# A change to a kernel

A Trainium2 kernel in Tile. Each change is traced through the code before it is run; then its result is given, and at the end why.

## The inputs

From the reference program:

~~~python
D_MODEL = 1024
BATCH = 1
SEQ = 1024
DEPTH = 1
DEC_BATCH = 8
DEC_SEQ = 4
PAST_LEN = 8192
PAGE_SIZE = 128
MIX_WIDTH = D_MODEL
HGRN_WIDTH = MIX_WIDTH // 2
RET_WIDTH = MIX_WIDTH - HGRN_WIDTH
HGRN_HEADS = 4
HGRN_HEAD_DIM = HGRN_WIDTH // HGRN_HEADS
RET_HEADS = 4
RET_HEAD_DIM = RET_WIDTH // RET_HEADS
IN_SIZES = [HGRN_WIDTH] * 4 + [RET_WIDTH] * 4
IN_COLS = sum(IN_SIZES)
D_FF = ((8 * D_MODEL // 3 + 255) // 256) * 256
CHUNK = 64
ROPE_BASE = 10000.0
DEEPNORM_ALPHA = (2.0 * DEPTH) ** 0.25
DEEPNORM_BETA = (8.0 * DEPTH) ** -0.25
EPS = 1e-5
kernel_name = "hymba_hgrn2_retnet_deepnorm_step"
F32 = jnp.float32
_first_inputs = setup_inputs
_narrow_inputs = setup_inputs
~~~

The reference program's inputs, by name, type and shape:

~~~text
x_prompt: float32 [1, 1024, 1024]
x_sample: float32 [8, 4, 1024]
state_hgrn: float32 [1, 8, 4, 128, 128]
state_ret: float32 [1, 8, 4, 128, 128]
w_in: float32 [1, 1024, 4096]
lb_logits: float32 [2, 512]
hgrn_norm_g: float32 [1, 4, 128]
ret_norm_g: float32 [1, 4, 128]
w_out: float32 [1, 1024, 1024]
ln1_g: float32 [1, 1024]
ln1_b: float32 [1, 1024]
w_gate: float32 [1, 1024, 2816]
w_up: float32 [1, 1024, 2816]
w_down: float32 [1, 2816, 1024]
ln2_g: float32 [1, 1024]
ln2_b: float32 [1, 1024]
~~~

## The kernel

This version passes the check below.

~~~python
from collections import deque
from contextlib import ExitStack
import numpy as np
import concourse.bass as bass
import concourse.tile as tile
from concourse import mybir
F32 = mybir.dt.float32
F32R = mybir.dt.float32r
I32 = mybir.dt.int32
U8 = mybir.dt.uint8
AF = mybir.ActivationFunctionType
ALU = mybir.AluOpType
P = 128
D = 1024
KT = D // P
NP = 1024
NS = 8
TS = 4
ND = NS * TS
T = NP + ND
C = 128
NCH = NP // C
H = 4
FF = 2816
NF = FF // P
CW = 352
NC3 = T // CW
PAST = 8192
RR = 1.1
RA = 1.5
RO = 1.4
RF = 1.0
RB = 1.5
CQ = T // 4
CHB = [(i * CQ, CQ) for i in range(4)]
NQ = 4
CBM = CW
RING = 8
W2 = (6, 5)
GO = [4, 5, 6, 7, 0, 1, 2, 3]
SG = (1, 3, 5, 7)
TV = (6, 7)
HK = KT // 2
HP = 500
TP = 2
TA = (2, 5)
LG = (0, 1, 3, 4, 6, 7)
ALPHA = 2.0 ** 0.25
EPS = 1e-5
MAGIC = float(0x5F3759DF)
LEVELS = [1, 2, 4, 8, 16, 32, 64]
SMALL = LEVELS[:5]
B32 = 32
GAM = [1.0 - 2.0 ** (-5 - h) for h in range(H)]
_CI = {}
def _consts():
    parts = ([], [])
    off = [0, 0]
    def put(name, a):
        a = np.asarray(a, np.float64).reshape(P, -1)
        g = 0 if name in ("ident", "mean", "one") else 1
        _CI[name] = (g, off[g], a.shape[1])
        off[g] += a.shape[1]
        parts[g].append(a)
    put("ident", np.eye(P))
    put("eye", np.tile(np.eye(B32), (P // B32, 1)))
    put("mean", np.full((P, P), 1.0 / D))
    j = np.arange(P)[:, None]
    i = np.arange(P)[None, :]
    put("dm", np.stack([(i >= j) * g ** (-(j + 1.0)) for g in GAM], 1))
    put("ku", np.stack([g ** (127.0 - np.arange(P)) for g in GAM], 1))
    c = np.ones((P, 2 * H, 9))
    for h, g in enumerate(GAM):
        c[:, H + h, :8] = (g ** (np.arange(P) + 1.0))[:, None]
    put("oc", c)
    put("oc2", c * c / P)
    t = np.arange(ND)
    put("crs", np.broadcast_to(np.stack([g ** (t % TS + 1.0) for g in GAM])[None], (P, H, ND)))
    js, is_ = t[:, None], t[None, :]
    dms = np.zeros((P, H, ND))
    for h, g in enumerate(GAM):
        dms[:ND, h] = ((js // TS == is_ // TS) & (is_ >= js)) * g ** np.maximum(is_ - js, 0.0)
    put("dms", dms)
    us = np.ones((P, H))
    for h, g in enumerate(GAM):
        us[:ND, h] = g ** (TS - 1.0 - t % TS)
    put("us", us)
    ms = np.zeros((P, NS))
    for p in range(96):
        ms[p, (p % ND) // TS] = 1.0
    put("ms", ms)
    put("one", np.ones((P, 1)))
    cst, csm = [np.concatenate(x, 1).astype(np.float32) for x in parts]
    masks = np.zeros((P, len(SMALL), 16), np.float32)
    for l, m in enumerate(SMALL):
        idx = [x for x in range(B32) if x & m]
        for q, x in enumerate(idx):
            for y in range(P):
                z = y % B32
                if not (z & m) and z // (2 * m) == x // (2 * m):
                    masks[y, l, q] = 1
    pos = np.concatenate([np.arange(NP), PAST + np.arange(ND) % TS]).astype(np.float32)
    half = P // 2
    inv = np.power(10000.0, (-np.arange(half, dtype=np.float32) / np.float32(half)).astype(np.float64)).astype(np.float32)
    ang = (pos[None, :] * inv[:, None]).astype(np.float32).astype(np.float64)
    cs = np.stack([np.concatenate([np.cos(ang)] * 2, 0), np.concatenate([-np.sin(ang), np.sin(ang)], 0)], 1)
    return cst, csm, masks.reshape(P, -1), cs.astype(np.float32)
_CST, _CSM, _MASKS, _CS = _consts()
def body(tc, ctx, a):
    nc = tc.nc
    V, S, G, PE = nc.vector, nc.scalar, nc.gpsimd, nc.tensor
    mul, add, sub = ALU.mult, ALU.add, ALU.subtract
    AX = mybir.AxisListType.X
    const = ctx.enter_context(tc.tile_pool(name="const", bufs=1))
    big = ctx.enter_context(tc.tile_pool(name="big", bufs=1))
    tmp = ctx.enter_context(tc.tile_pool(name="tmp", bufs=1))
    wp = ctx.enter_context(tc.tile_pool(name="wp", bufs=1))
    psb = {}
    def pj():
        return psb["p"].tile([P, 512], F32, tag="pj", name="pj", bufs=psb["pj"])
    def mx():
        return psb["p"].tile([P, 512], F32, tag="mx", name="mx", bufs=8 - psb["pj"])
    X = big.tile([P, 2, KT, T], F32R, name="X")
    cst = const.tile([P, a["cst"].shape[1]], F32, name="cst")
    par = const.tile([P, 2 * H + 4 * KT], F32, name="par")
    lbt = const.tile([P, 2, H], F32, name="lbt")
    dram = ctx.enter_context(tc.tile_pool(name="dram", bufs=1, space=bass.MemoryType.DRAM))
    xc = dram.tile([KT, P, T], F32, name="xc")
    wc = dram.tile([KT, P, D], F32, name="wc")
    csts = [cst]
    def K_(name):
        g, o, n = _CI[name]
        return csts[g][:, o:o + n]
    ident = K_("ident")
    gh = par[:, 0:2 * H]
    l1g, l1b, l2g, l2b = [par[:, 2 * H + i * KT:2 * H + (i + 1) * KT] for i in range(4)]
    side = deque()
    done = set()
    credit = [0.0]
    def step():
        while side:
            try:
                next(side[0][1])
                return True
            except StopIteration:
                done.add(side.popleft()[0])
        return False
    def drain(key):
        while key not in done and any(k == key for k, _ in side):
            step()
    def tick(rate):
        credit[0] += rate
        while credit[0] >= 1.0:
            credit[0] -= 1.0
            if not step():
                credit[0] = 0.0
    def split(hi, lo, src, eng=None):
        S.copy(hi, src)
        (eng or V).tensor_tensor(lo, src, hi.bitcast(F32), op=sub)
    def ring():
        return [wp.tile([P, HK * P], F32R, tag=t, name=t, bufs=RING) for t in ("bh", "bl")]
    def load_raw(src, shape=(P, KT, P)):
        raw = wp.tile(list(shape), F32, tag="wr", name="wr", bufs=3)
        nc.sync.dma_start(raw, src)
        return raw
    def block(src, eng=None, dst=None):
        hi, lo = dst or [t.rearrange("p (k n) -> p k n", n=src.shape[2]) for t in ring()]
        split(hi, lo, src, eng or G)
        return hi, lo
    def load_w(src, shape=(P, KT, P), eng=None, cen=False, keep=None, dst=None):
        raw = load_raw(src, shape)
        if cen:
            flat = raw.rearrange("p k n -> p (k n)")
            mn = tmp.tile([P, 1], F32, tag="mn", name="mn", bufs=2)
            V.tensor_reduce(mn, flat, axis=AX, op=add)
            V.tensor_scalar(mn, mn, -1.0 / D, None, op0=mul)
            V.tensor_scalar(flat, flat, mn, None, op0=add)
        if keep is not None:
            keep.append(raw)
        h = shape[1] // 2
        return [block(raw[:, i * h:i * h + h], eng[i] if isinstance(eng, tuple) else eng, dst and dst[i]) for i in range(2)]
    def newton(dst, var, y, t):
        V.tensor_scalar(y.bitcast(I32), var.bitcast(I32), -0.5, MAGIC, op0=mul, op1=add)
        for it in range(3):
            V.tensor_tensor(t, var, y, op=mul)
            V.scalar_tensor_tensor(t, t, -0.5, y, op0=mul, op1=mul)
            V.scalar_tensor_tensor(dst if it == 2 else y, t, 1.5, y, op0=add, op1=mul)
    def group(out, ls, rs, rate):
        n = len(ls) * 3
        i = 0
        for (lh, ll), (rh, rl) in zip(ls, rs):
            for l, r in ((lh, rh), (lh, rl), (ll, rh)):
                PE.matmul(out, l, r, start=(i == 0), stop=(i == n - 1))
                i += 1
            if i == n // 2:
                tick(rate)
        tick(rate)
    def wk(w):
        return [(hi[:, k], lo[:, k]) for hi, lo in w for k in range(hi.shape[1])]
    def xk(c0, n):
        return [(X[:, 0, k, c0:c0 + n], X[:, 1, k, c0:c0 + n]) for k in range(KT)]
    with ExitStack() as ctxA:
        psb["p"] = ctxA.enter_context(tc.tile_pool(name="psa", bufs=1, space=bass.MemoryType.PSUM))
        psb["pj"] = 3
        pa = ctxA.enter_context(tc.tile_pool(name="pa", bufs=1))
        def slot(tag, bufs, shape=(P, T), dt=F32):
            return pa.tile(list(shape), dt, tag=tag, name=tag, bufs=bufs)
        q0, k0 = slot("q", 2), slot("k", 2)
        cs = [slot("f", 2) for _ in range(2)]
        xr = [slot(f"M{k}", 1) for k in range(KT)]
        w0 = wp.tile([P, KT, P], F32, tag="wr", name="wr", bufs=3)
        w0b = []
        xs = pa.tile([P, KT, ND], F32, name="xs")
        masks = pa.tile([P, len(SMALL), 16], U8, name="masks")
        csts.append(pa.tile([P, a["csm"].shape[1]], F32, name="csm"))
        for i in range(2):
            ks = slice(4 * i, 4 * i + 4)
            nc.sync.dma_start(w0[:, ks], a["w_in"][4 * H][:, ks])
            w0b.append(block(w0[:, ks], V))
            for k in range(4 * i, 4 * i + 4):
                nc.sync.dma_start(xr[k][:, 0:CW], a["xT"][k, :, 0:CW])
                split(X[:, 0, k, 0:CW], X[:, 1, k, 0:CW], xr[k][:, 0:CW])
        pre = {4 * H: w0b, 5 * H: load_w(a["w_in"][5 * H], eng=V)}
        for c in range(1, NC3):
            sl = slice(c * CW, (c + 1) * CW)
            for k in range(KT):
                nc.sync.dma_start(xr[k][:, sl], a["xT"][k, :, sl])
                split(X[:, 0, k, sl], X[:, 1, k, sl], xr[k][:, sl])
                if c == NC3 - 1:
                    G.tensor_copy(xs[:, k], xr[k][:, NP:T])
            cl = slice(0, CW) if c == 1 else slice(CW, T)
            for i in range(2):
                nc.sync.dma_start(cs[i][:, cl], a["cs"][:, i, cl])
        nc.sync.dma_start(cst, a["cst"])
        nc.sync.dma_start(csts[1], a["csm"])
        nc.sync.dma_start(par, a["par"])
        lraw = pa.tile([P, 2, H], F32, name="lraw")
        nc.sync.dma_start(lraw, a["lb"])
        mraw = pa.tile([P, CBM], F32, tag="sg", name="sg", bufs=3)[:, :len(SMALL) * 16]
        nc.sync.dma_start(mraw, a["masks"])
        V.tensor_copy(masks.rearrange("p l n -> p (l n)"), mraw)
        mxl = pa.tile([P, H], F32, name="mxl")
        V.tensor_tensor(mxl, lraw[:, 0], lraw[:, 1], op=ALU.max)
        V.tensor_tensor(lraw, lraw, mxl.unsqueeze(1).to_broadcast([P, 2, H]), op=sub)
        S.activation(lraw, lraw, AF.Exp)
        V.tensor_tensor(mxl, lraw[:, 0], lraw[:, 1], op=add)
        V.reciprocal(mxl, mxl)
        V.tensor_tensor(lbt[:, 0], lraw[:, 0], mxl, op=mul)
        V.tensor_scalar(lbt[:, 1], lbt[:, 0], -1.0, 1.0, op0=mul, op1=add)
        rate = [RR]
        def proj(mt, chunks=[(c * CW, CW) for c in range(NC3)]):
            w = pre.pop(mt) if mt in pre else load_w(a["w_in"][mt])
            for c0, n in chunks:
                out = pj()[:, :n]
                group(out, wk(w), xk(c0, n), rate[0])
                yield slice(c0, c0 + n), out
        def sigt(n=CW):
            return pa.tile([P, CBM], F32, tag="sg", name="sg", bufs=3)[:, :n]
        vt = {}
        def proj_v(g, pair):
            raws = []
            ws = [load_w(a["w_v"][g * 2 + pair, kh], (P, 4, 256), eng=V if g and not pair else None, keep=raws) for kh in range(2)]
            v0, v1 = slot("v", 3, (P, NCH, P)), slot("v", 3, (P, NCH, P))
            vs = pa.tile([ND, 256], F32, tag="vs", name="vs", bufs=1)
            vst = pa.tile([96, 256], F32R, tag="vst", name="vst", bufs=1)
            bank = pj()
            for i in range(2):
                for b in range(4):
                    k = b if i == 0 else 4 + b
                    PE.matmul(bank[ND * b:ND * b + ND, :256], xs[:, k], raws[k // 4][:, k % 4], start=(i == 0), stop=(i == 1))
            S.copy(vs, bank[:ND, :256])
            for b in range(1, 4):
                V.tensor_tensor(vs, vs, bank[ND * b:ND * b + ND, :256], op=add)
            wv = [x for w in ws for x in wk(w)]
            for w in range(NCH):
                if w % 2 == 0:
                    bank = pj()
                out = bank[:, (w % 2) * 256:(w % 2) * 256 + 256]
                group(out, xk(w * C, C), wv, rate[0] * 0.72)
                if w % 2 == 1:
                    b4 = bank.rearrange("p (w h d) -> p w h d", w=2, h=2)
                    for hh, v in enumerate((v0, v1)):
                        S.copy(v[:, w - 1:w + 1], b4[:, :, hh])
            S.copy(vst[0:ND], vs)
            S.copy(vst[2 * ND:3 * ND], vs)
            V.tensor_tensor(vst[ND:2 * ND], vs, vst[0:ND].bitcast(F32), op=sub)
            for hh, v in enumerate((v0, v1)):
                vt[g, 2 * pair + hh] = (v, vs[:, hh * P:(hh + 1) * P], vst[:, hh * P:(hh + 1) * P])
        qf = {}
        def proj_hqf(h):
            q, k, f = slot("q", 2), slot("k", 2), slot("f", 2)
            for sl, out in proj(h):
                sg = sigt()
                S.activation(sg, out, AF.Sigmoid)
                V.tensor_tensor(q[:, sl], out, sg, op=mul)
            for sl, out in proj(H + h):
                sg = sigt()
                S.activation(sg, out, AF.Sigmoid)
                V.tensor_scalar(f[:, sl], sg, lbt[:, 1, h:h + 1], lbt[:, 0, h:h + 1], op0=mul, op1=add)
                sg = sigt()
                S.activation(sg, out, AF.Sigmoid, scale=-1.0)
                V.tensor_scalar(k[:, sl], sg, lbt[:, 1, h:h + 1], None, op0=mul)
            qf[0, h] = (q, k, f)
        def proj_rqk(h):
            q, k = (q0, k0) if h == 0 else (slot("q", 2), slot("k", 2))
            gens = [(proj(4 * H + h), q, 1.0), (proj(5 * H + h), k, P ** -0.5)]
            for gen, dst, sc in gens * NC3 if h == 0 else [x for x in gens for _ in range(NC3)]:
                sl, out = next(gen)
                sw = sigt()
                S.activation(sw[0:64], out[64:128], AF.Copy, scale=sc)
                S.activation(sw[64:128], out[0:64], AF.Copy, scale=sc)
                t1 = pa.tile([P, CW], F32, tag="t1", name="t1", bufs=2)
                V.scalar_tensor_tensor(t1, out, sc, cs[0][:, sl], op0=mul, op1=mul)
                G.tensor_tensor(sw, sw, cs[1][:, sl], op=mul)
                V.tensor_tensor(dst[:, sl], t1, sw, op=add)
            qf[1, h] = (q, k, None)
        M = {}
        def xmean():
            for c in range(NC3):
                sl = slice(c * CW, (c + 1) * CW)
                zs = pa.tile([P, CW], F32, tag="zs", name="zs", bufs=1)
                for k in range(1, KT):
                    G.tensor_tensor(zs, xr[0][:, sl] if k == 1 else zs, xr[k][:, sl], op=add)
                    if k % 2:
                        yield
                for _ in range(3):
                    yield
                mu = mx()[:, :CW]
                PE.matmul(mu, K_("mean"), zs, start=True, stop=True)
                yield
                for k in range(KT):
                    V.tensor_tensor(xr[k][:, sl], xr[k][:, sl], mu, op=sub)
                    nc.sync.dma_start(xc[k, :, sl], xr[k][:, sl])
                    if k % 2:
                        yield
        def wmean(k):
            wrow = load_raw(a["w_or"][k].rearrange("p (k n) -> p k n", n=P)).rearrange("p k n -> p (k n)")
            mn = tmp.tile([P, 1], F32, tag="mn", name="mn", bufs=2)
            V.tensor_reduce(mn, wrow, axis=AX, op=add)
            V.tensor_scalar(mn, mn, -1.0 / D, None, op0=mul)
            S.activation(wrow, wrow, AF.Identity, bias=mn)
            nc.sync.dma_start(wc[k], wrow)
        def msplit(gi, sl):
            split(X[:, 0, gi, sl], X[:, 1, gi, sl], M[gi // H, gi % H][:, sl], G if gi in SG else V)
        def gate(g, h):
            drain((g, h))
            m = M[g, h]
            last = (g, h) == (0, H - 1)
            for sl, out in proj((3 if g == 0 else 7) * H + h, *[CHB] * last):
                sg = sigt(sl.stop - sl.start)
                S.activation(sg, out, AF.Sigmoid)
                V.tensor_tensor(sg, out, sg, op=mul)
                V.tensor_tensor(m[:, sl], m[:, sl], sg, op=mul)
                if last:
                    for gi in GO:
                        msplit(gi, sl)
        hat = []
        qm = []
        def hgrn_scores(q, k, f, ats):
            if not hat:
                hat.append(slot("at", 1, (P, NCH, C)))
                G.memset(hat[0], 0.0)
            at = hat[0]
            ain = slot("ain", 1, (P, NCH, B32))
            eye = K_("eye")
            for l, m in enumerate([0] + LEVELS):
                for hf in range(2):
                    c4 = range(4 * hf, 4 * hf + 4)
                    h4 = slice(4 * hf, 4 * hf + 4)
                    smp = hf == 1 and m < TS
                    a_ps = mx()
                    if m <= 16:
                        w = 16 if m else B32
                        def cols(t, o):
                            r = t[:, o:o + B32]
                            return r.rearrange("p (b t m) -> p b t m", t=2, m=m)[:, :, 1] if m else r
                        def into(p0, o):
                            r = a_ps[p0:p0 + B32, o:o + w]
                            return r.rearrange("p (b m) -> p b m", m=m) if m else r
                        for c in c4:
                            for b in range(4):
                                o = c * C + b * B32
                                PE.matmul(into(B32 * b, (c % 4) * w), k[:, o:o + B32], cols(q, o), start=True, stop=True)
                        if smp:
                            PE.matmul(into(0, 4 * w), k[:, NP:T], cols(q, NP), start=True, stop=True)
                    elif m == 32:
                        for c in c4:
                            for b in (0, 2):
                                o = c * C + b * B32
                                PE.matmul(a_ps[B32 * b:B32 * b + B32, (c % 4) * B32:(c % 4 + 1) * B32],
                                          k[:, o:o + B32], q[:, o + B32:o + 2 * B32], start=True, stop=True)
                    else:
                        for c in c4:
                            o = c * C
                            PE.matmul(a_ps[0:64, (c % 4) * 64:(c % 4 + 1) * 64], k[:, o:o + 64], q[:, o + 64:o + C], start=True, stop=True)
                    c0, c1 = hf * (NP // 2), (T if smp else (hf + 1) * (NP // 2))
                    if m == 0:
                        V.tensor_tensor(q[:, c0:c1], q[:, c0:c1], f[:, c0:c1], op=mul)
                        V.tensor_tensor(ain[:, h4], a_ps[:, 0:4 * B32].rearrange("p (c i) -> p c i", c=4),
                                        eye.unsqueeze(1).to_broadcast([P, 4, B32]), op=mul)
                        if smp:
                            V.tensor_tensor(ats, a_ps[:ND, 4 * B32:5 * B32], eye[:ND], op=mul)
                        yield
                        continue
                    qv, kv, fv = [t[:, c0:c1].rearrange("p (b t m) -> p b t m", t=2, m=m) for t in (q, k, f)]
                    n2 = (c1 - c0) // (2 * m)
                    V.tensor_tensor(qv[:, :, 1], qv[:, :, 1], fv[:, :, 0, 0:1].to_broadcast([P, n2, m]), op=mul)
                    V.tensor_tensor(kv[:, :, 0], kv[:, :, 0], fv[:, :, 1, 0:1].to_broadcast([P, n2, m]), op=mul)
                    V.tensor_tensor(fv[:, :, 0, 0], fv[:, :, 0, 0], fv[:, :, 1, 0], op=mul)
                    if m <= 16:
                        mk = masks[:, l - 1].rearrange("p (b m) -> p b m", m=m)
                        V.copy_predicated(
                            ain[:, h4].rearrange("p c (b t m) -> p c b t m", t=2, m=m)[:, :, :, 1],
                            mk.unsqueeze(1).to_broadcast([P, 4, 16 // m, m]),
                            a_ps[:, 0:64].rearrange("p (c b m) -> p c b m", c=4, m=m))
                        if smp:
                            V.copy_predicated(ats.rearrange("p (b t m) -> p b t m", t=2, m=m)[:, :, 1], mk[:ND],
                                              a_ps[:ND, 64:80].rearrange("p (b m) -> p b m", m=m))
                    elif m == 32:
                        for b in (0, 2):
                            r = slice(B32 * b, B32 * b + B32)
                            S.copy(at[r, h4, B32 * (b + 1):B32 * (b + 2)], a_ps[r, 0:4 * B32].rearrange("p (c i) -> p c i", c=4))
                    else:
                        S.copy(at[0:64, h4, 64:C], a_ps[0:64, 0:256].rearrange("p (c i) -> p c i", c=4))
                    yield
            for b in range(4):
                r = slice(B32 * b, B32 * b + B32)
                (S.copy if b % 2 else V.tensor_copy)(at[r, :, r], ain[r])
            return at
        def ret_scores(h, q, k, ats, qs):
            at = slot("at", 1, (P, NCH, C))
            dm = K_("dm").rearrange("p (h i) -> p h i", h=H)[:, h]
            for b in range(2):
                a_ps = mx()
                for c in range(4):
                    cc = slice((4 * b + c) * C, (4 * b + c + 1) * C)
                    PE.matmul(a_ps[:, c * C:(c + 1) * C], k[:, cc], q[:, cc], start=True, stop=True)
                V.tensor_tensor(at[:, 4 * b:4 * b + 4], a_ps.rearrange("p (c i) -> p c i", c=4),
                                dm.unsqueeze(1).to_broadcast([P, 4, C]), op=mul)
                yield
            s_ps = mx()
            PE.matmul(s_ps[:ND, :ND], k[:, NP:T], q[:, NP:T], start=True, stop=True)
            V.tensor_tensor(ats, s_ps[:ND, :ND], K_("dms").rearrange("p (h i) -> p h i", h=H)[:ND, h], op=mul)
            G.tensor_tensor(qs, q[:, NP:T], K_("crs").rearrange("p (h i) -> p h i", h=H)[:, h], op=mul)
            return at
        def mixer(g, h):
            q, k, f = qf.pop((g, h))
            gi = g * H + h
            ss = slot("ss", 1, (P, NS, P))
            nc.sync.dma_start(ss, a["st"][g][0, :, h].rearrange("s d e -> d s e"))
            ats = pa.tile([ND, ND], F32, tag="ats", name="ats", bufs=1)
            vb = []
            if g == 0:
                at = yield from hgrn_scores(q, k, f, ats)
                qs = q[:, NP:T]
            else:
                qs = pa.tile([P, ND], F32, tag="qs", name="qs", bufs=1)
                at = yield from ret_scores(h, q, k, ats, qs)
            v, vs, vst = vt.pop((g, h))
            for b in range(2):
                vb.append(pa.tile([96, 4, P], F32R, tag="vb", name="vb", bufs=2))
                G.tensor_tensor(vb[b], vst.bitcast(F32).unsqueeze(1).to_broadcast([96, 4, P]),
                                K_("ms")[:96, 4 * b:4 * b + 4].unsqueeze(2).to_broadcast([96, 4, P]), op=mul)
            if not qm:
                qm.append(pa.tile([P, NS // 2, 2, ND], F32, tag="qm", name="qm", bufs=1))
                G.memset(qm[0], 0.0)
            for u in range(2):
                G.tensor_copy(qm[0][:, :, u, TS * u:TS * u + TS], qs.rearrange("p (j u r) -> p j u r", u=2, r=TS)[:, :, u])
            tk = slot("tk", 1, (P, NCH, P))
            for b in range(2):
                t_ps = mx()
                for c in range(4):
                    PE.transpose(t_ps[:, c * C:(c + 1) * C], k[:, (4 * b + c) * C:(4 * b + c + 1) * C], ident)
                S.activation(tk[:, 4 * b:4 * b + 4], t_ps.rearrange("p (c d) -> p c d", c=4), AF.Copy,
                             scale=1.0 if g == 0 else K_("ku")[:, h:h + 1])
                yield
            s_ps = mx()
            PE.transpose(s_ps[:ND, :P], k[:, NP:T], ident)
            ks = pa.tile([ND, P], F32, tag="ks", name="ks", bufs=1)
            kst = pa.tile([96, P], F32R, tag="kst", name="kst", bufs=1)
            S.activation(ks, s_ps[:ND, :P], AF.Copy, scale=1.0 if g == 0 else K_("us")[:ND, h:h + 1])
            S.copy(kst[0:ND], ks)
            S.copy(kst[ND:2 * ND], ks)
            V.tensor_tensor(kst[2 * ND:3 * ND], ks, kst[0:ND].bitcast(F32), op=sub)
            st = slot("S", 1, (P, NCH, P))
            for b in range(2):
                d_ps = mx()
                for c in range(4):
                    PE.matmul(d_ps[:, c * P:(c + 1) * P], tk[:, 4 * b + c], v[:, 4 * b + c], start=True, stop=True)
                for c in range(4):
                    cc = 4 * b + c
                    if cc == 0:
                        V.tensor_copy(st[:, 0], d_ps[:, 0:P])
                    else:
                        dec = f[:, cc * C:cc * C + 1] if g == 0 else float(GAM[h] ** C)
                        V.scalar_tensor_tensor(st[:, cc], st[:, cc - 1], dec, d_ps[:, c * P:(c + 1) * P], op0=mul, op1=add)
                yield
            nc.sync.dma_start(a["so"][g][0, 0, h], st[:, NCH - 1])
            os_ps = mx()
            for u in range(2):
                for j in range(4):
                    PE.matmul(os_ps[ND * j:ND * j + ND, :P], qm[0][:, j, u], ss[:, 2 * j + u], start=(u == 0), stop=False)
            for j in range(4):
                PE.matmul(os_ps[ND * j:ND * j + 2 * TS, :P], ats[:, 2 * TS * j:2 * TS * j + 2 * TS], vs, start=False, stop=True)
            ot = slot("tk", 1, (P, NCH, P))
            ots = pa.tile([P, P], F32, tag="ots", name="ots", bufs=1)
            sq = pa.tile([P, NCH + 1], F32, tag="sq", name="sq", bufs=2)
            S.activation(ots, os_ps[:, :P], AF.Square)
            V.tensor_reduce(sq[:, NCH:NCH + 1], ots, axis=AX, op=add)
            yield
            o_ps = []
            for b in range(2):
                o = mx()
                o_ps.append(o)
                for c in range(4):
                    cc = 4 * b + c
                    PE.matmul(o[:, c * P:(c + 1) * P], at[:, cc], v[:, cc], start=True, stop=(cc == 0))
                    if cc:
                        PE.matmul(o[:, c * P:(c + 1) * P], q[:, cc * C:(cc + 1) * C], st[:, cc - 1], start=False, stop=True)
                S.activation(ot[:, 4 * b:4 * b + 4], o.rearrange("p (c d) -> p c d", c=4), AF.Square)
                V.tensor_reduce(sq[:, 4 * b:4 * b + 4], ot[:, 4 * b:4 * b + 4], axis=AX, op=add)
                yield
            V.tensor_tensor(sq, sq, K_("oc2").rearrange("p (h c) -> p h c", c=9)[:, gi], op=mul)
            V.tensor_scalar(sq, sq, EPS, None, op0=add)
            rs = pa.tile([P, NCH + 1], F32, tag="rs", name="rs", bufs=2)
            ny, nt = [pa.tile([P, NCH + 1], F32, tag=t, name=t, bufs=1) for t in ("ny", "nt")]
            newton(rs, sq, ny, nt)
            if g == 1:
                V.tensor_tensor(rs, rs, K_("oc").rearrange("p (h c) -> p h c", c=9)[:, gi], op=mul)
            for b in range(2):
                V.tensor_tensor(ot[:, 4 * b:4 * b + 4], o_ps[b].rearrange("p (c d) -> p c d", c=4),
                                rs[:, 4 * b:4 * b + 4].unsqueeze(2).to_broadcast([P, 4, P]), op=mul)
            V.tensor_scalar(ots, os_ps[:, :P], rs[:, NCH:NCH + 1], None, op0=mul)
            for b in range(2):
                d_ps = mx()
                PE.matmul(d_ps, kst, vb[b].rearrange("p s e -> p (s e)"), start=True, stop=True)
                if g == 0:
                    for s in range(4):
                        s4 = 4 * b + s
                        V.scalar_tensor_tensor(ss[:, s4], ss[:, s4], f[:, NP + TS * s4:NP + TS * s4 + 1],
                                               d_ps[:, s * P:(s + 1) * P], op0=mul, op1=add)
                else:
                    V.scalar_tensor_tensor(ss[:, 4 * b:4 * b + 4], ss[:, 4 * b:4 * b + 4], float(GAM[h] ** TS),
                                           d_ps.rearrange("p (s e) -> p s e", s=4), op0=mul, op1=add)
                yield
            nc.sync.dma_start(a["sso"][g][0, :, h].rearrange("s d e -> d s e"), ss)
            yield
            m = slot(f"M{gi}", 1)
            M[g, h] = m
            gsc = gh[:, gi:gi + 1]
            for b in range(2):
                t_ps = mx()
                for c in range(4):
                    PE.transpose(t_ps[:, c * C:(c + 1) * C], ot[:, 4 * b + c], ident)
                S.activation(m[:, 4 * b * C:(4 * b + 4) * C], t_ps, AF.Copy, scale=gsc)
                yield
            t_ps = mx()
            PE.transpose(t_ps[:, :P], ots, ident)
            S.activation(m[:, NP:T].rearrange("p (j r) -> p j r", j=4), t_ps[:, :P].rearrange("p (j n) -> p j n", j=4)[:, :, :2 * TS],
                         AF.Copy, scale=gsc)
        def mix(g, h):
            rate[0] = RR if g else RA
            side.append(((g, h), mixer(g, h)))
        side.append(("xc", xmean()))
        proj_rqk(0)
        proj_v(1, 0)
        mix(1, 0)
        proj_rqk(1)
        mix(1, 1)
        proj_rqk(2)
        proj_v(1, 1)
        mix(1, 2)
        proj_rqk(3)
        mix(1, 3)
        proj_hqf(0)
        proj_v(0, 0)
        mix(0, 0)
        proj_hqf(1)
        mix(0, 1)
        gate(1, 0)
        proj_hqf(2)
        proj_v(0, 1)
        mix(0, 2)
        gate(1, 1)
        wmean(0)
        wmean(1)
        proj_hqf(3)
        mix(0, 3)
        wmean(2)
        wmean(3)
        gate(1, 2)
        wmean(4)
        wmean(5)
        gate(1, 3)
        wmean(6)
        wmean(7)
        gate(0, 0)
        gate(0, 1)
        gate(0, 2)
        wo = {}
        def w_out(m):
            wo[m] = load_w(wc[:, :, m * P:(m + 1) * P].rearrange("k p n -> p k n"))
        gate(0, 3)
        for m in range(2):
            w_out(m)
    with ExitStack() as ctxB:
        psb["p"] = ctxB.enter_context(tc.tile_pool(name="psb", bufs=1, space=bass.MemoryType.PSUM, reuse_waits="tile"))
        psb["pj"] = 4
        pb = ctxB.enter_context(tc.tile_pool(name="pb", bufs=1, reuse_waits="tile"))
        Y = pb.tile([P, KT, T], F32, name="Y")
        XB = pb.tile([P, 2, 3, HK, T // 2], F32R, name="XB")
        def tt(tag, n=CQ, bufs=2):
            return pb.tile([P, CQ], F32, tag=tag, name=tag, bufs=bufs)[:, :n]
        def ut():
            return tt("u", bufs=6)
        def qs_(q):
            return slice(q * CQ, (q + 1) * CQ)
        def windows(n):
            return list(range(0, n - P, P)) + [n - P]
        def spread(rs, n):
            rb = mx()[:, :n]
            for j, o in enumerate(windows(n)):
                PE.matmul(rb[:, P * j:min(P * j + P, n)], rs[:, j:j + 1].to_broadcast([P, P]), ident[:, P * j - o:P], start=True, stop=True)
            return rb
        def rstd(parts, n):
            offs = windows(n)
            nw = len(offs)
            vp = mx()
            for j, o in enumerate(offs):
                for i, s2 in enumerate(parts):
                    PE.matmul(vp[:, j:j + 1], s2[:, o:o + P], K_("one"), start=(i == 0), stop=(i == len(parts) - 1))
            var, t = [vp[:, 8 * i:8 * i + nw] for i in (1, 2)]
            y = tmp.tile([P, 4], F32, tag="ny4", name="ny4", bufs=2)[:, :nw]
            rs = tmp.tile([P, 4], F32, tag="rs3", name="rs3", bufs=2)[:, :nw]
            with tc.high_priority(offset=HP):
                V.tensor_scalar(var, vp[:, :nw], 1.0 / D, EPS, op0=mul, op1=add)
                newton(rs, var, y, t)
            return rs
        def norm(q, g, b, final, w1=3, w2=3):
            n, sl = CQ, qs_(q)
            yield
            s2 = tt("s2")
            for m in range(KT):
                q2 = mx()[:, :n] if m else s2
                S.activation(q2, Y[:, m, sl], AF.Square)
                if m:
                    V.tensor_tensor(s2, s2, q2, op=add)
                if m % 2:
                    yield
            for _ in range(w1):
                yield
            rs = rstd([s2], n)
            for _ in range(w2):
                yield
            rb = spread(rs, n)
            for m in range(KT):
                y = Y[:, m, sl]
                V.tensor_tensor(y, y, rb, op=mul)
                if m in TA:
                    V.tensor_scalar(y, y, g[:, m:m + 1], b[:, m:m + 1], op0=mul, op1=add)
                else:
                    S.activation(y, y, AF.Identity, bias=b[:, m:m + 1], scale=g[:, m:m + 1])
                if final:
                    nc.sync.dma_start(a["yT"][m, :, sl], y)
                else:
                    split(X[:, 0, m, sl], X[:, 1, m, sl], y, G if m in LG else V)
                if m % 2 and m < KT - 1:
                    yield
        zm = {}
        def total(q):
            zm[q] = ut()
            for m in range(1, KT):
                G.tensor_tensor(zm[q], Y[:, 0, qs_(q)] if m == 1 else zm[q], Y[:, m, qs_(q)], op=add)
                yield
        def center(q, mc):
            for m in range(KT):
                y = Y[:, m, qs_(q)]
                G.tensor_tensor(y, y, mc, op=sub)
                yield
        def norm_tail(q, parts, g, b):
            sl = qs_(q)
            rb = spread(rstd(parts, CQ), CQ)
            for m in range(KT):
                y = Y[:, m, sl]
                V.tensor_tensor(y, y, rb, op=mul)
                if m not in TV:
                    S.activation(y, y, AF.Identity, bias=b[:, m:m + 1], scale=g[:, m:m + 1])
                else:
                    V.tensor_scalar(y, y, g[:, m:m + 1], b[:, m:m + 1], op0=mul, op1=add)
                nc.sync.dma_start(a["yT"][m, :, sl], y)
        BX = {"B11": (0, 0), "B21": (1, 0), "B22": (1, 1), "T1": (0, 1)}
        def btile(n, pr, k):
            if n in BX:
                i, j = BX[n]
                return [X[:, hl, HK * i + k, qs_(2 * pr + j)] for hl in range(2)]
            return [XB[:, hl, int(n[1]) - 2, k, pr * CQ:(pr + 1) * CQ] for hl in range(2)]
        def tokens(n, pr):
            return [btile(n, pr, k) for k in range(HK)]
        def combine(pr):
            s0, s1 = qs_(2 * pr), qs_(2 * pr + 1)
            yield
            for k in range(HK):
                t3, t2, t4 = [mx()[:, :CQ] for _ in range(3)]
                V.tensor_tensor(t3, Y[:, HK + k, s1], Y[:, k, s1], op=sub)
                V.tensor_tensor(t2, t3, Y[:, k, s0], op=add)
                split(*btile("T3", pr, k), t3)
                yield
                V.tensor_tensor(t4, Y[:, HK + k, s0], t2, op=sub)
                split(*btile("T2", pr, k), t2)
                split(*btile("T4", pr, k), t4)
                yield
        def combine1(pr):
            for k in range(HK):
                t1 = mx()[:, :CQ]
                V.tensor_tensor(t1, Y[:, k, qs_(2 * pr + 1)], Y[:, k, qs_(2 * pr)], op=sub)
                split(*btile("T1", pr, k), t1)
                yield
        def blocks(src, c, eng=None):
            E = eng or G
            w1, w2 = load_raw(src[c]), load_raw(src[c + 1])
            a11, a12, a21, a22 = w1[:, :HK], w1[:, HK:], w2[:, :HK], w2[:, HK:]
            out = {"A11": block(a11, eng)}
            f1 = pb.tile([P, HK, P], F32, tag="s1", name="s1", bufs=1)
            E.tensor_tensor(f1, a21, a22, op=add)
            E.tensor_tensor(a21, a11, a21, op=sub)
            E.tensor_tensor(a11, f1, a11, op=sub)
            out["S2"] = block(a11, eng)
            out["S3"] = block(a21, eng)
            out["S1"] = block(f1, eng)
            out["A12"] = block(a12, eng)
            E.tensor_tensor(a12, a12, a11, op=sub)
            out["A22"] = block(a22, eng)
            out["S4"] = block(a12, eng)
            return out
        def unit(w, prs, fin, rate):
            X_, Y_, Q_, Z_, u = {}, {}, {}, {}, {}
            near = (X_, Y_, Q_, Z_) if len(prs) == 1 else (X_, Y_)
            def product(wn, xn, bank, first):
                for pr in prs:
                    if first:
                        bank[pr] = (pj if any(bank is n for n in near) else mx)()[:, :CQ]
                    hi, lo = w[wn]
                    rs = tokens(xn, pr)
                    n = 0
                    for k in range(HK):
                        for l, r in ((hi, 0), (hi, 1), (lo, 0)):
                            PE.matmul(bank[pr], l[:, k], rs[k][r], start=(first and n == 0), stop=(n == 3 * HK - 1), skip_group_check=not first)
                            n += 1
                    yield pr
                    tick(rate)
            for pr in product("A11", "B11", X_, True):
                u[pr] = ut()
                with tc.high_priority(offset=HP):
                    S.copy(u[pr], X_[pr])
            for pr in product("S2", "T2", Y_, True):
                with tc.high_priority(offset=HP):
                    V.tensor_tensor(u[pr], Y_[pr], u[pr], op=add)
            v = {}
            for pr in product("S3", "T3", Q_, True):
                v[pr] = ut()
                with tc.high_priority(offset=HP):
                    V.tensor_tensor(v[pr], Q_[pr], u[pr], op=add)
            for pr in product("S1", "T1", Z_, True):
                with tc.high_priority(offset=HP):
                    fin(1, 1, pr, Z_[pr], v[pr])
            for pr in product("A12", "B21", X_, False):
                with tc.high_priority(offset=HP):
                    fin(0, 0, pr, X_[pr], None)
            for pr in product("A22", "T4", Q_, False):
                with tc.high_priority(offset=HP):
                    fin(1, 0, pr, Q_[pr], u[pr])
            for pr in product("S4", "B22", Z_, False):
                with tc.high_priority(offset=HP):
                    fin(0, 1, pr, Z_[pr], u[pr])
        def hid(dt):
            return pb.tile([P, CQ], dt, tag="h", name="h", bufs=16)
        def gate_fin(h):
            def fin(i, j, pr, ps, u):
                g = h[i, 2 * pr + j] = hid(F32)
                if u is not None:
                    V.tensor_tensor(g, ps, u, op=add)
                S.activation(g, ps if u is None else g, AF.Silu)
            return fin
        def up_fin(h):
            def fin(i, j, pr, ps, u):
                g, f = h[i, 2 * pr + j], ut()
                if u is None:
                    V.tensor_tensor(f, ps, g, op=mul)
                else:
                    V.tensor_tensor(f, ps, u, op=add)
                    V.tensor_tensor(f, f, g, op=mul)
                h[i, 2 * pr + j] = hi, lo = hid(F32R), hid(F32R)
                split(hi, lo, f)
            return fin
        def gu(i, wg, wu, q, h, rate):
            po = []
            for w in (wg, wu):
                out = pj()[:, :CQ]
                group(out, wk(w), xk(q * CQ, CQ), rate)
                po.append(out)
            sg = ut()
            h[i, q] = hi, lo = hid(F32R), hid(F32R)
            with tc.high_priority(offset=HP):
                S.activation(sg, po[0], AF.Silu)
                V.tensor_tensor(sg, sg, po[1], op=mul)
                split(hi, lo, sg)
        def down(wd, h, qs, first, rate, squares=None, banks=(pj, mx)):
            for j in (1, 0):
                for q in qs:
                    for mm in range(HK):
                        m = HK * j + mm
                        out = banks[mm % len(banks)]()[:, :CQ]
                        n = 0
                        for i in range(2):
                            hi, lo = wd[i][j]
                            for w, x in ((hi, 0), (hi, 1), (lo, 0)):
                                PE.matmul(out, w[:, mm], h[i, q][x], start=(n == 0), stop=(n == 5))
                                n += 1
                        y = Y[:, m, qs_(q)]
                        with tc.high_priority(offset=HP):
                            if first:
                                V.scalar_tensor_tensor(y, y, ALPHA, out, op0=mul, op1=add)
                            else:
                                V.tensor_tensor(y, y, out, op=add)
                            if squares is not None:
                                squares(m, y)
                        tick(rate)
        def xload(q, m):
            nc.sync.dma_start(Y[:, m, qs_(q)], xc[m, :, qs_(q)])
        def oproj(pr):
            qs = (2 * pr, 2 * pr + 1)
            for i, m in enumerate(list(range(KT))[::1 - 2 * pr]):
                if m not in wo:
                    w_out(m)
                    wo.pop(m - 2 if pr == 0 else m + 2, None)
                for q in qs:
                    out = pj()[:, :CQ]
                    group(out, wk(wo[m]), xk(q * CQ, CQ), RO)
                    y = Y[:, m, qs_(q)]
                    V.scalar_tensor_tensor(y, y, ALPHA, out, op0=mul, op1=add)
                    if pr == 0:
                        xload(q + 2, m)
            for q in qs:
                side.append((("n1", q), norm(q, l1g, l1b, False)))
            side.append((("cb", pr), combine(pr)))
        for q in range(2):
            for m in range(KT):
                xload(q, m)
        for pr in range(2):
            oproj(pr)
        def wdown(p, **kw):
            return [load_w(a["w_down"][2 * p + i].rearrange("p (k n) -> p k n", n=P), cen=True, **{k: v[i] for k, v in kw.items()}) for i in range(2)]
        NPAIR = NF // 2
        h = {}
        ws = [[load_w(a[n][t]) for n in ("w_gate", "w_up")] for t in range(2)]
        for q in range(NQ):
            drain(("n1", q))
            for i in range(2):
                gu(i, *ws[i], q, h, RB)
            if q % 2:
                side.append((("c1", q // 2), combine1(q // 2)))
        wd = wdown(0)
        for pr in range(2):
            drain(("c1", pr))
            down(wd, h, (2 * pr, 2 * pr + 1), True, RB / 2, banks=(pj,))
        while step():
            pass
        for p in range(1, NPAIR - 1):
            h = {}
            if p <= NQ:
                side.append(("t", total(p - 1)))
            unit(blocks(a["w_gate"], 2 * p), (0, 1), gate_fin(h), RF)
            unit(blocks(a["w_up"], 2 * p), (0, 1), up_fin(h), RF)
            while step():
                pass
            if p <= NQ:
                mu = mx()[:, :CQ]
                PE.matmul(mu, K_("mean"), zm[p - 1], start=True, stop=True)
                mc = ut()
                S.copy(mc, mu)
                side.append(("c", center(p - 1, mc)))
            down(wdown(p), h, (0, 2, 1, 3), False, RF / 2)
        p = NPAIR - 1
        h = {}
        unit(blocks(a["w_gate"], 2 * p), (0, 1), gate_fin(h), RF)
        w = blocks(a["w_up"], 2 * p)
        unit(w, (0,), up_fin(h), RF)
        wd = wdown(p, eng=((V, G), (V, G)), dst=[[[XB[:, hl, j, :, i * P:(i + 1) * P] for hl in range(2)] for j in range(2)] for i in range(2)])
        for q in range(2):
            down(wd, h, [q], False, RF / 2, banks=(pj,))
            side.append((("n2", q), norm(q, l2g, l2b, True)))
        unit(w, (1,), up_fin(h), RB)
        down(wd, h, [2], False, RB / 2, banks=(pj,))
        side.append((("n2", 2), norm(2, l2g, l2b, True, 1, 1)))
        s2, parts = ut(), []
        def squares(m, y):
            q2 = s2 if m == HK else ut()
            S.activation(q2, y, AF.Square)
            if m != HK and len(seen) < KT - TP:
                V.tensor_tensor(s2, s2, q2, op=add)
            else:
                parts.append(q2)
            seen.append(m)
        seen = []
        down(wd, h, [3], False, RB / 2, squares, banks=(pj,))
        while step():
            pass
        norm_tail(3, parts, l2g, l2b)
_OUT = {
    "yT": (KT, P, T),
    "hp": (1, 1, H, P, P),
    "rp": (1, 1, H, P, P),
    "hs": (1, NS, H, P, P),
    "rs": (1, NS, H, P, P),
}
def _layout(inputs):
    f = lambda n: np.asarray(inputs[n])
    c = np.ascontiguousarray
    x = np.concatenate([f("x_prompt").reshape(NP, D), f("x_sample").reshape(ND, D)], 0)
    w_in = f("w_in")[0]
    w4 = w_in.reshape(KT, P, 8, 512)
    wv = np.stack([w4[:, :, 2], w4[:, :, 6]], 0).reshape(2, 2, 4, P, 2, 256)
    col = lambda n: f(n).reshape(-1, P).T
    ins = {
        "xT": c(x.T).reshape(KT, P, T),
        "w_in": c(w_in.reshape(KT, P, 32, P).transpose(2, 1, 0, 3)),
        "w_v": c(wv.transpose(0, 4, 1, 3, 2, 5)).reshape(4, 2, P, 4, 256),
        "w_out": c(f("w_out")[0].reshape(KT, P, KT, P).transpose(2, 1, 0, 3)),
        "w_or": c(f("w_out")[0].reshape(KT, P, D)),
        "w_gate": c(f("w_gate")[0].reshape(KT, P, NF, P).transpose(2, 1, 0, 3)),
        "w_up": c(f("w_up")[0].reshape(KT, P, NF, P).transpose(2, 1, 0, 3)),
        "w_down": c(f("w_down")[0].reshape(NF, P, D)),
        "lb": c(f("lb_logits").reshape(2, H, P).transpose(2, 0, 1)),
        "par": c(np.concatenate([col("hgrn_norm_g"), col("ret_norm_g"), col("ln1_g"), col("ln1_b"), col("ln2_g"), col("ln2_b")], 1)),
        "sh": c(f("state_hgrn")),
        "sr": c(f("state_ret")),
        "cst": _CST,
        "csm": _CSM,
        "masks": _MASKS,
        "cs": _CS,
    }
    return ins
def _program(ins):
    import concourse.bacc as _bacc
    nc = _bacc.Bacc("TRN2", target_bir_lowering=False, num_devices=1, dynamic_dma_scratch_size=2048)
    a = {n: nc.dram_tensor(f"in_{n}", v.shape, mybir.dt.from_np(v.dtype), kind="ExternalInput").ap() for n, v in ins.items()}
    for n, s in _OUT.items():
        a["o_" + n] = nc.dram_tensor(f"out_{n}", s, F32, kind="ExternalOutput").ap()
    a["st"] = [a["sh"], a["sr"]]
    a["so"] = [a["o_hp"], a["o_rp"]]
    a["sso"] = [a["o_hs"], a["o_rs"]]
    a["yT"] = a["o_yT"]
    with tile.TileContext(nc, schedule_with_timeline_sim=True) as tc, ExitStack() as ctx:
        body(tc, ctx, a)
    return nc
def kernel(**inputs):
    from concourse.bass_utils import run_bass_kernel_spmd as _run
    ins = _layout(inputs)
    nc = _program(ins)
    r = _run(nc, [{f"in_{n}": v for n, v in ins.items()}], core_ids=[0]).results[0]
    y = r["out_yT"].reshape(D, T).T
    yp = np.ascontiguousarray(y[:NP]).reshape(1, NP, D)
    ys = np.ascontiguousarray(y[NP:]).reshape(NS, TS, D)
    return yp, ys, r["out_hp"], r["out_rp"], r["out_hs"], r["out_rs"]
~~~

## The check

Each version is built for the chip and then run in the instruction-level simulator with its race detector on. The run must end, and the outputs must be finite and agree with the reference within bounds. A version can fail by a data race, a semaphore race, a deadlock, NaN or inf, wrong values, a read of memory that it has not written, or a refusal by the build. The simulator fills memory that was never written with NaN and refuses most reads of bytes that still belong to an earlier tile. Tile gives a tile its slot at its first write; tiles of one tag take their slots in the order in which the code first writes them, while other ready work may be reordered; a deadlock over slots is found when the kernel is built. The race detector takes semaphore waits and drains, with what follows from them, as order. Queue order serves between TensorE's matmuls and transposes, except in the row-tile case below; on another engine it does not order a compute instruction's write after an earlier compute instruction's read, whatever the distance. It also counts as data races, when nothing orders them, two engines on one PSUM bank and 32-partition quadrant, reads included; two matmuls from different row tiles of one tiling mode into one bank and quadrant; and two Pool instructions in which different Q7 cores both read or both write the same 16 partitions, the cores being counted from each operand's start partition. A wait on an engine's compute instruction covers its earlier compute instructions. Most reads of SBUF or PSUM bytes last written under another tensor's name are refused, padding included.

## Change 1, to the kernel above

~~~diff
--- before.py
+++ after.py
@@ -207,12 +207,14 @@
             return pa.tile(list(shape), dt, tag=tag, name=tag, bufs=bufs)
         q0, k0 = slot("q", 2), slot("k", 2)
         cs = [slot("f", 2) for _ in range(2)]
-        xr = [slot(f"M{k}", 1) for k in range(KT)]
         w0 = wp.tile([P, KT, P], F32, tag="wr", name="wr", bufs=3)
         w0b = []
         xs = pa.tile([P, KT, ND], F32, name="xs")
         masks = pa.tile([P, len(SMALL), 16], U8, name="masks")
         csts.append(pa.tile([P, a["csm"].shape[1]], F32, name="csm"))
+        zs = pa.tile([P, CW], F32, name="zs")
+        t1s = [pa.tile([P, CW], F32, name="t1") for _ in range(2)]
+        xr = [slot(f"M{k}", 1) for k in range(KT)]
         for i in range(2):
             ks = slice(4 * i, 4 * i + 4)
             nc.sync.dma_start(w0[:, ks], a["w_in"][4 * H][:, ks])
@@ -309,7 +311,8 @@
                 sw = sigt()
                 S.activation(sw[0:64], out[64:128], AF.Copy, scale=sc)
                 S.activation(sw[64:128], out[0:64], AF.Copy, scale=sc)
-                t1 = pa.tile([P, CW], F32, tag="t1", name="t1", bufs=2)
+                t1 = t1s[0]
+                t1s.reverse()
                 V.scalar_tensor_tensor(t1, out, sc, cs[0][:, sl], op0=mul, op1=mul)
                 G.tensor_tensor(sw, sw, cs[1][:, sl], op=mul)
                 V.tensor_tensor(dst[:, sl], t1, sw, op=add)
@@ -318,7 +321,6 @@
         def xmean():
             for c in range(NC3):
                 sl = slice(c * CW, (c + 1) * CW)
-                zs = pa.tile([P, CW], F32, tag="zs", name="zs", bufs=1)
                 for k in range(1, KT):
                     G.tensor_tensor(zs, xr[0][:, sl] if k == 1 else zs, xr[k][:, sl], op=add)
                     if k % 2:
~~~

### Trace

1. The diff, hunk by hunk.
 - Hunk 1 moves `xr = [slot(f"M{k}", 1) ...]` below `xs`, `masks` and `csm`. It also creates `zs` once, and `t1s`, a list of two `[P, CW]` F32 tiles, both `name="t1"`, with neither `tag` nor `bufs`.
 - Hunk 2, in `proj_rqk`, replaces the per-chunk `t1` tile (tag `t1`, `bufs=2`) by `t1s[0]` followed by `t1s.reverse()`.
 - Hunk 3, in `xmean`, removes the per-chunk `zs` tile, so its body uses the outer `zs`.

2. The moved `xr`. Tags `M0` to `M7` keep `[P, T]` F32 and one slot each. The first writers are still `nc.sync.dma_start(xr[k][:, 0:CW], ...)`, which come after the new line. Does a read precede the definition? `block(w0[:, ks], V)` does not touch `xr`, and `G.tensor_copy(xs[:, k], xr[k][:, NP:T])` runs later. The later `slot(f"M{gi}", 1)` in `mixer` still comes after `xr`'s last use in code order. The order of the `tile()` calls moves no first write, so this closes.

3. Single `zs`. There are three trips, c=0,1,2. At k=1 GpSimd writes all 352 columns from `xr[0]` and `xr[1]`; k=2..7 accumulate; then `PE.matmul(mu, K_("mean"), zs, ...)` reads. On trip c=1 the k=1 write follows PE's read of trip 0. Is this write-after-read ordered? Both accesses touch the same bytes of one tile, and Tile tracks WAR there, so a semaphore wait is generated. The tile has tag `zs` alone in its pool, one slot, and nothing else waits for that slot. Every byte read by PE was written under this name. Closed.

4. Tags of `t1s`. Pool `pa` is opened with `bufs=1`. Each of these tiles, without a `tag`, takes its default tag from its name, and tiles of one tag share `bufs` slots. Both tiles come from one expression and carry `name="t1"`, so on either reading of "name" (the list's one call site or the given string) they share a tag. The slot count is 1, because the `bufs=2` of the old line is gone. Call the tiles A (`t1s[0]` at first) and B.

5. Trips of `proj_rqk(0)`. `gens * NC3` gives six trips.
 - Trip 1: `t1 = t1s[0]` is A, and the list becomes [B, A]. The first write of A by `V.scalar_tensor_tensor(t1, out, ...)` takes the only slot.
 - Trip 2: B. Its first write needs a slot of that tag.
 - Trip 3: A again, trip 4 B, trip 5 A, trip 6 B.
 `proj_rqk(1)`, `(2)` and `(3)` bring six more each, 24 in all, so A is used last in trip 23 and B in trip 24.

6. When is A's slot released? The release depends on all accessors of A, trip 23's `V.tensor_tensor(dst[:, sl], t1, sw, op=add)` included. B's first write in trip 2 therefore waits for trip 23.

7. Could other ready work be reordered so that trips 3, 5, ..., 23 finish ahead of trip 2? Each trip holds a PSUM tile `out` from `pj()`, with `psb["pj"] = 3` slots. In trip 2, `out` is read by the blocked `V.scalar_tensor_tensor`, so its bank stays held. Trips 4 and 6 also need B and hold two more. After trip 6 all three `pj` slots belong to blocked trips, so the `pj` tile of trip 7 can never be first written, and trip 23 is beyond reach. The `sg` tag, also three slots, stops likewise: the `sw` of trips 2, 4 and 6 is read by the final add, which needs B. The cycle is: B waits for A's release, A's release waits for trip 23, and trip 23 waits for banks that B's trips hold.

8. Had the two tiles received separate slots, the alternation would be ordinary. A's write in trip 3 follows trip 1's add on VectorE, with Tile's tracked dependence, and both tiles are SBUF F32 of 352 columns, the old shape. The fault therefore rests only on the shared tag with its one slot.

9. Space. `zs` is unchanged, and tag `t1` shrinks from two slots of 1408 bytes to one, so growth cannot cause a refusal.

10. Weighing. The moved `xr` and the hoisted `zs` close. The two live `t1` tiles on one slot block every schedule, and slot allocation meets the cycle while the kernel is being built, before any access runs. The forecast is a deadlock over slots at trip 2 of `proj_rqk(0)`. The remaining doubt is whether two tiles of one name without a tag really share a slot.

Verdict before the run: it deadlocks (chance of passing: 9 in 100).

### Result

The version deadlocked.

~~~text
DeadlockException: Deadlock detected!
Tile ss_1274 (needed by I-1275, InstDMACopy from kernel.py::452) is waiting for a slot of tag 'ss' (without tag= or offset=, a tile's tag is its name) of pool 'pa' (bufs=1); all of that tag's slots are held by ss_915.
Tile t1_91 (needed by I-286, InstTensorScalarPtr from kernel.py::316) is waiting for a slot of tag 't1' (without tag= or offset=, a tile's tag is its name) of pool 'pa' (bufs=1); all of that tag's slots are held by t1_90.
Tile pj_456 (needed by I-457, InstMatmult from kernel.py::272) is waiting for a slot of tag 'pj' (without tag= or offset=, a tile's tag is its name) of pool 'psa' (bufs=3); all of that tag's slots are held by pj_254, pj_320, pj_396.
Tile wr_1147 (needed by I-1148, InstDMACopy from kernel.py::164) is waiting for a slot of tag 'wr' (without tag= or offset=, a tile's tag is its name) of pool 'wp' (bufs=3); all of that tag's slots are held by wr_432, wr_442, wr_971.
Tile bh_973 (needed by I-975, InstTensorCopy from kernel.py::158) is waiting for a slot of tag 'bh' (without tag= or offset=, a tile's tag is its name) of pool 'wp' (bufs=8); all of that tag's slots are held by bh_434, bh_438, bh_444, bh_448, bh_705, bh_709, bh_816, bh_820.
If the tiles on a line above must be live at the same time, raise bufs= for their tag or give some of them another tag.
  line 961, in kernel: nc = _program(ins)
  line 955, in _program: with tile.TileContext(nc, schedule_with_timeline_sim=True) as tc, ExitStack() as ctx:
~~~

## Trying a fix

Steps 4 to 6 found it: t1_90 is A and holds the only slot of tag 't1' in pool 'pa' (bufs=1), and t1_91 is B, whose first write I-286 waits. Step 7 names the stalled pj line, pj_254, pj_320 and pj_396. The repair must give both live tiles slots.

~~~diff
--- before.py
+++ after.py
@@ -214,5 +214,5 @@
         csts.append(pa.tile([P, a["csm"].shape[1]], F32, name="csm"))
         zs = pa.tile([P, CW], F32, name="zs")
-        t1s = [pa.tile([P, CW], F32, name="t1") for _ in range(2)]
+        t1s = [pa.tile([P, CW], F32, name="t1", bufs=2) for _ in range(2)]
         xr = [slot(f"M{k}", 1) for k in range(KT)]
         for i in range(2):
~~~

With bufs=2 the tiles A and B each take a slot of tag t1 and keep it, so trip 2 no longer waits for trip 23. Reuse across trips is a write after a read on VectorE, which Tile tracks. Tag t1 returns to its old 2816 bytes per partition and zs is unchanged, so space is as before. The held zs orders GpSimd behind the earlier matmul. A small doubt is left over a changed schedule or the slot order of the moved tiles. Chance of passing: 91 in 100.

The patched version passed the check.

The run confirms that with `bufs=2` the build finds no slot deadlock and the whole version passes; it was not run on a chip. The patch cures the fault: both `t1` tiles stay live in two slots, with no line of the change taken back and no overlap given up by the patch. The code shows no other place to mend.

## Why change 1 failed

The message states the deciding rule: without `tag=` or `offset=`, a tile's tag is its name. The hoisted line gives no `bufs=` either, so the slot count comes from the pool, here `bufs=1` of `pa`. Before the change the `t1` line had its own `bufs=2`, and each trip made a fresh tile that was released after that trip's final add. The hoisted tiles carried neither protection.

On a chip. The build stops while the instructions are being ordered, so no program exists and nothing reaches a chip.

The trace in hindsight. Steps 4 to 7 decide it and hold: one shared tag, one slot, and a holder last used in trip 23.

Step 7 leaves a gap with "the `pj` tile of trip 7": the call after `proj_rqk(0)` is `proj_v(1, 0)`, whose `bank` asks for `pj` first. It is pj_456 of the message: line 272 is the `PE.matmul` into `bank` in `proj_v`. The conclusion of the step stands. Its `sg` block is not in the message.

The message settles the doubt of step 10: the tag is the name. The moved `xr` and single `zs`, closed in steps 2 and 3, are kept in the patched version, which passes. So does the alternation of two tiles with a slot each, which step 8 called ordinary.

To carry over. When per-iteration tiles with `tag=` and `bufs=` are hoisted into a list of long-lived tiles, check that those live at the same time have separate tags or that their shared tag has enough slots. A tile without `tag=` or `offset=` takes its name as its tag, a tile without `bufs=` takes the pool's count, and a tile keeps its slot until its last use.
